# A change to a kernel

A Trainium2 kernel in Tile. Each change is traced through the code before it is run; then its result is given, and at the end why.

## The inputs

From the reference program:

~~~python
D_MODEL = 1024
BATCH = 1
SEQ = 2048
DEPTH = 1
GRID_W = 64
D_MIX = D_MODEL
D_ATT = D_MIX // 2
D_HG = D_MIX - D_ATT
ATT_HEADS = 8
ATT_HEAD_DIM = D_ATT // ATT_HEADS
HG_HEADS = 4
HG_HEAD_DIM = D_HG // HG_HEADS
WIN_ROWS_MAX = 8
WIN_COLS = 16
Q_BLOCK_W = 16
K_BLOCK_W = 32
HG_CHUNK = 64
IN_WIDTHS = (D_ATT, D_ATT, D_ATT, D_ATT, D_HG, D_HG, D_HG, D_HG, D_HG)
D_IN = sum(IN_WIDTHS)
LN_EPS = 1e-5
RMS_EPS = 1e-6
DEEPNORM_ALPHA = (2.0 * DEPTH) ** 0.25
DEEPNORM_BETA = (8.0 * DEPTH) ** -0.25
kernel_name = "hymba_natten_hgrn2_deepnorm_encoder"
_first_inputs = setup_inputs
_narrow_inputs = setup_inputs
~~~

The reference program's inputs, by name, type and shape:

~~~text
x: float32 [1, 2048, 1024]
w_in: float32 [1, 1024, 4608]
b_in: float32 [1, 4608]
rpb: float32 [1, 8, 15, 31]
lb_fwd_logits: float32 [2, 512]
lb_bwd_logits: float32 [2, 512]
hg_norm_gain: float32 [1, 512]
w_out: float32 [1, 1024, 1024]
b_out: float32 [1, 1024]
ln_gain: float32 [1, 1024]
ln_bias: float32 [1, 1024]
~~~

## The kernel

This version passes the check below. Parts that the changes do not touch are left out, as marked.

~~~python
from contextlib import ExitStack
import numpy as np
import concourse.bacc as _bacc
import concourse.bass as bass
import concourse.tile as tile
from concourse import mybir
from concourse.bass_utils import run_bass_kernel_spmd
from concourse.masks import make_identity
F32 = mybir.dt.float32
F32R = mybir.dt.float32r
I32 = mybir.dt.int32
U8 = mybir.dt.uint8
AF = mybir.ActivationFunctionType
ALU = mybir.AluOpType
P = 128
T = 2048
D = 1024
ROWS, COLS = 32, 64
TB = 512
NTB = T // TB
KT = D // P
ATT_HEADS, DH = 8, 64
HG_HEADS = 4
NCHUNK = 36
LEVELS = (1, 2, 4, 8, 16, 32, 64)
# ... lines 26 to 37 stand in the diff
NEG = -1e30
WIN_C0 = (0, 8, 24, 40)
WIN_W = (24, 32, 32, 24)
GROUP_RC = ((0, 1, 2), (1, 2, 3, 4), (3, 4, 5, 6), (5, 6, 7))
GROUP_VAR = (0, 1, 1, 2)
def _bias_index():
    out = {}
    for var, g in ((0, 0), (1, 1), (2, 3)):
        for j in range(4):
# ... lines 47 to 53 left out
            rs = np.clip(qr - 4, 0, ROWS - 8)[:, None]
            cs = np.clip(qc - 8, 0, COLS - 16)[:, None]
            ok = (kr >= rs) & (kr < rs + 8) & (kc >= cs) & (kc < cs + 16)
            dr = np.where(ok, kr[None, :] - qr[:, None] + 7, 0)
            dc = np.where(ok, kc[None, :] - qc[:, None] + 15, 0)
            out[var, j] = (dr, dc, ok)
    return out
def _build():
    nc = _bacc.Bacc("TRN2", target_bir_lowering=False, num_devices=1, dynamic_dma_scratch_size=4096)
    def din(name, shape):
        return nc.dram_tensor("in_%s_dram" % name, shape, F32, kind="ExternalInput").ap()
    x_in = din("x", (T, D))
# ... lines 66 to 73 stand in the diff
    wo_in = din("w_out", (KT, P, D))
    vec_in = din("vecs", (3, P, D))
    out = nc.dram_tensor("out_0_dram", (T, D), F32, kind="ExternalOutput").ap()
    with tile.TileContext(nc) as tc, ExitStack() as top:
        cp = top.enter_context(tc.tile_pool(name="consts", bufs=1))
        xwp = top.enter_context(tc.tile_pool(name="xw", bufs=16))
        wp = top.enter_context(tc.tile_pool(name="w", bufs=2))
        rawp = top.enter_context(tc.tile_pool(name="raw", bufs=5))
        hp = top.enter_context(tc.tile_pool(name="h", bufs=HB))
        pp = top.enter_context(tc.tile_pool(name="psum", bufs=2, space=bass.MemoryType.PSUM))
# ... lines 84 to 90 stand in the diff
            return hp.tile([P, TB], F32, tag="h", name=name)
        ident = cp.tile([P, P], F32, name="ident")
# ... lines 93 to 105 stand in the diff
                tc.add_manual_dep(i.ins, issued[0].ins.name, mybir.DependencyInfo(mybir.DependencyClass.NoSync, mybir.DependencyReason.DATA), reason="order")
            issued[0] = i
        def mm(out, lhsT, rhs, start, stop, **kw):
            in_order(nc.tensor.matmul(out, lhsT=lhsT, rhs=rhs, start=start, stop=stop, **kw))
        def transpose(out, in_):
            in_order(nc.tensor.transpose(out=out, in_=in_, identity=ident))
        last_split = [None]
        def after_x(i):
            tc.add_manual_dep(i.ins, last_split[0].ins.name, mybir.DependencyInfo(mybir.DependencyClass.NoSync, mybir.DependencyReason.DATA), reason="order")
        def split(dst, raw, scale=None):
            hi, lo = dst[:, 0], dst[:, 1]
            if scale is None:
                nc.scalar.copy(out=hi, in_=raw)
                last_split[0] = nc.vector.tensor_tensor(out=lo, in0=raw, in1=hi.bitcast(F32), op=ALU.subtract)
            else:
                nc.scalar.activation(hi, raw, AF.Copy, scale=scale)
                nc.vector.scalar_tensor_tensor(out=lo, in0=raw, scalar=scale, in1=hi.bitcast(F32), op0=ALU.mult, op1=ALU.subtract)
        def load_x(tb):
            tiles = []
            for kt in range(KT):
                raw = rawp.tile([P, TB], F32, tag="raw", name="xraw")
# ... lines 127 to 131 left out
        def warm():
            z = wk("AH", [P, 4, HC], F32).rearrange("p a b -> p (a b)")
            nc.vector.memset(z, 0.0)
            ps = ps_tile("ms", "warm")
            for _ in range(7):
                mm(ps[:, 0:256], z[:, 0:P], z, True, True)
        def first_loads():
            wa = wp.tile([P, 2, KT, P], F32R, tag="w", name="wt")
            wraw = [rawp.tile([P, KT // 2, P], F32, tag="raw", name="wraw") for _ in range(2)]
            tiles = [xwp.tile([P, 2, TB], F32R, tag="xw", name="xt") for _ in range(KT)]
            def half(o, kt, n):
                cs = slice(o * 256, o * 256 + 256)
                raw = h_tile("xraw").rearrange("p (k t) -> p k t", k=2)
# ... lines 145 to 147 left out
            for kt in range(0, KT, 2):
                part = wraw[kt // 4][:, kt % 4:kt % 4 + 2]
# ... lines 150 to 160 left out
        def load_w(c):
            w = wp.tile([P, 2, KT, P], F32R, tag="w", name="wt")
            for i in range(2):
                raw = rawp.tile([P, KT // 2, P], F32, tag="raw", name="wraw")
                nc.sync.dma_start(out=raw, in_=w_in[c, :, i * 4:i * 4 + 4])
                split(w[:, :, i * 4:i * 4 + 4], raw, 0.125 if c < 4 else None)
            return w
# ... lines 168 to 181 stand in the diff
        def evac_plain(ps, c, view=None):
            t = h_tile("hp")
            if view is None:
                nc.scalar.activation(t, ps, AF.Identity, bias=b_sb[:, c:c + 1])
            elif view == "q":
                nc.scalar.activation(t.rearrange("p (c r) -> p c r", r=8), ps.rearrange("p (r c) -> p c r", c=COLS), AF.Identity, bias=b_sb[:, c:c + 1])
# ... lines 188 to 194 left out
            t = h_tile("ht")
            nc.scalar.activation(t, ps, AF.Tanh, bias=bs_sb[:, c:c + 1], scale=0.5)
            return t
        def evac_silu(ps, c):
            t = evac_tanh(ps, c)
            u = h_tile("hu")
            nc.scalar.activation(u, ps, AF.Identity, bias=bs_sb[:, c:c + 1], scale=0.5)
            nc.vector.scalar_tensor_tensor(out=u, in0=t, scalar=1.0, in1=u, op0=ALU.add, op1=ALU.mult)
            return u
        def spill(t, name):
            d = dr.tile([P, t.shape[1]], F32, name=name)
            nc.gpsimd.dma_start(out=d, in_=t)
            return d
        def newton_rsqrt(x, n, name):
# ... lines 209 to 211 left out
            nc.vector.tensor_scalar(out=y.bitcast(I32), in0=a.bitcast(I32), scalar1=-1.0, scalar2=float(0x5F3759DF), op0=ALU.mult, op1=ALU.add)
            for _ in range(3):
                nc.vector.tensor_tensor(out=a, in0=y, in1=y, op=ALU.mult)
                nc.vector.scalar_tensor_tensor(out=a, in0=a, scalar=-0.5, in1=x, op0=ALU.mult, op1=ALU.mult)
                nc.vector.scalar_tensor_tensor(out=y, in0=a, scalar=1.5, in1=y, op0=ALU.add, op1=ALU.mult)
            return y
        cat = [[dr.tile([P, TB], F32, name="cat%d_%d" % (k, b)) for b in range(NTB)] for k in range(KT)]
# ... lines 219 to 247 stand in the diff
                if tb not in xts:
# ... lines 249 to 260 stand in the diff
            warm()
            ws[0, "q"], ws[0, "zf"], xts[0] = first_loads()
            first_consts()
            prepare(jobs[2])
            banks = [ps_tile("pj", "pj"), ps_tile("pj", "pj")]
            for o in range(2):
                cs = slice(o * 256, o * 256 + 256)
                for ps, what in zip(banks, ("q", "zf")):
# ... lines 269 to 274 left out
                    if o == 1:
                        gots[0][what, 0] = evac_plain(ps, 16) if what == "q" else evac_tanh(ps, 20)
                        yield 1
            for m, job in enumerate(jobs):
                if m < 2:
                    continue
                n, what, c, tb, key = job
                got = gots[n]
                after = jobs[m + 1:m + 2]
                prepare(job)
# ... lines 285 to 291 stand in the diff
                    ps = ps_tile("pj", "pj")
                    for kt in range(KT):
                        for i, (a, b) in enumerate(((0, 0), (1, 0), (0, 1))):
                            mm(ps, w[:, a, kt], xt[kt][:, b], kt == 0 and i == 0, kt == KT - 1 and i == 2)
                            if not (kt == KT - 1 and i == 2):
                                yield 1
# ... lines 298 to 354 stand in the diff
            return bass.AP(tensor=a.tensor, offset=a.offset, ap=ap)
        class HG:
            def __init__(self):
                self.rings = {}
            def next(self, tag):
                t, n = self.rings.get(tag) or (wk(tag, [P, 4, P]), 0)
# ... lines 361 to 367 stand in the diff
            for d, t in ((0, tf), (1, tbk)):
                nc.vector.tensor_scalar(out=PP[:, d], in0=t, scalar1=fb[:, d, u:u + 1], scalar2=fa[:, d, u:u + 1], op0=ALU.mult, op1=ALU.add)
                nc.scalar.activation(ST[:, 3 * d], t, AF.Identity, bias=fb[:, d, u:u + 1], scale=fn[:, d, u:u + 1])
            ks = wk("ks", [P, TB], F32)
            nc.vector.tensor_tensor(out=ks, in0=ST[:, 0], in1=ST[:, 3], op=ALU.add)
            yield 1
            nc.vector.tensor_tensor(out=ST[:, 2], in0=q, in1=PP[:, 0], op=ALU.mult)
            nc.vector.tensor_tensor(out=ST[:, 1], in0=q, in1=PP[:, 1], op=ALU.mult)
# ... lines 376 to 378 left out
            def score(pl, km, qm):
                for c in range(4):
                    for e in range(2):
                        cs = slice(c * P + e * HC, c * P + e * HC + HC)
# ... lines 383 to 388 left out
            def visit():
                banks = [ps_tile("ms", "plev").rearrange("p (i c t) -> p i c t", i=2, c=4) for _ in range(2)]
# ... lines 391 to 396 left out
                done = list(zip(held, places))
                held.clear()
                return done
            def collect(done):
                for (l, km, qm), pl in done:
                    if l is None:
                        nc.vector.tensor_tensor(out=AH, in0=pl, in1=idh.unsqueeze(1).to_broadcast([P, 4, HC]), op=ALU.mult)
                    elif km is not None:
                        nc.vector.copy_predicated(AH, masks[:, l].unsqueeze(1).to_broadcast([P, 4, HC]), pl)
                    else:
                        nc.scalar.copy(out=A[0:HC, :, HC:P], in_=pl[0:HC])
                        nc.scalar.copy(out=A[HC:P, :, 0:HC], in_=pl[HC:P])
                        nc.vector.tensor_copy(out=A[0:HC, :, 0:HC], in_=AH[0:HC])
                        nc.vector.tensor_copy(out=A[HC:P, :, HC:P], in_=AH[HC:P])
            held.append((None, ks, q))
            yield 1
# ... lines 413 to 418 stand in the diff
                    qm = wk("qm", [P, TB], F32)
                    nc.scalar.copy(out=qm.rearrange("p (n h b) -> p n h b", h=2, b=B), in_=mix(ST, 1, 2, B, 0, TB))
                    held.append((l, km, qm))
                else:
                    held.append((l, None, None))
                done = visit() if len(held) == 4 else ()
# ... lines 425 to 437 left out
            dec = wk("dec", [P, 2, 4], F32)
# ... lines 439 to 441 left out
                pk = ps_tile("ms", "pk")
# ... lines 443 to 448 left out
            pu = ps_tile("ms", "pu").rearrange("p (c t) -> p c t", c=4)
            for c in range(4):
                mm(pu[:, c], kts[0][:, c], vt[:, c], True, True)
            pub = ps_tile("ms", "pub").rearrange("p (c t) -> p c t", c=4)
            for c in range(4):
                mm(pub[:, c], kts[1][:, c], vt[:, c], True, True)
            ub = wk("ub", [P, 4, P], F32)
            nc.scalar.copy(out=ub, in_=pub)
            yield 1
            po = ps_tile("ms", "po").rearrange("p (c t) -> p c t", c=4)
            S = st.Sf
            for c in range(4):
                mm(po[:, c], A[:, c], vt[:, c], c == 0, S is None and c == 0, skip_group_check=True)
            for c in range(4):
                if S is not None:
                    mm(po[:, c], ST[:, 2, c * P:(c + 1) * P], S, False, True, skip_group_check=True)
                Sn = st.next("Sf")
                if S is None:
                    nc.vector.tensor_copy(out=Sn, in_=pu[:, c])
                else:
                    nc.vector.scalar_tensor_tensor(out=Sn, in0=S, scalar=dec[:, 0, c:c + 1], in1=pu[:, c], op0=ALU.mult, op1=ALU.add)
                S = Sn
                yield 0.25
# ... lines 472 to 478 stand in the diff
            hi = 4 if S is not None else 3
            pb = ps_tile("ms", "pb").rearrange("p (c t) -> p c t", c=4)
            for c in (3, 2, 1, 0):
                if S is not None:
                    mm(pb[:, c], Qg[:, c * P:(c + 1) * P], S, True, True)
                    Sn = st.next("Sb")
                    nc.vector.scalar_tensor_tensor(out=Sn, in0=S, scalar=r["dec"][:, 1, c:c + 1], in1=ub[:, c], op0=ALU.mult, op1=ALU.add)
                    S = Sn
                else:
                    S = ub[:, c]
                yield 0.25
            st.Sb = S
            nc.vector.tensor_tensor(out=op[:, 0:hi], in0=op[:, 0:hi], in1=pb[:, 0:hi], op=ALU.add)
            for c in range(4):
                nc.scalar.activation(pb[:, c], op[:, c], AF.Square, accum_out=ms[:, tb, c:c + 1])
        def hg_norm(rs, ms):
# ... lines 495 to 509 stand in the diff
            st = HG()
            st.Sb = None
            if half == 0:
                st.Sf = None
                for tb in (0, 1):
                    r = yield from hg_phase1(u, tb, h, st)
                    dk = cp.tile([P, 2, 4], F32, name="dk%d_%d" % (u, tb))
                    nc.vector.tensor_copy(out=dk, in_=r["dec"])
                    hg_saved[u, tb] = dict(
# ... lines 519 to 525 stand in the diff
                    ahead()
                    yield TAIL
                return
            st.Sf = st.next("Sf")
            nc.sync.dma_start(out=st.Sf, in_=hg_saved[u])
            rs = {}
            for tb in (2, 3):
                rs[tb] = yield from hg_phase1(u, tb, h, st)
            ms = wk("ms", [P, NTB, 4])
            def fetch(tb):
                s = hg_saved[u, tb]
                Qg = h_tile("rQg")
                nc.sync.dma_start(out=Qg, in_=s["Qg"])
                ub = wk("ub", [P, 4, P], F32)
                nc.sync.dma_start(out=ub.rearrange("p a b -> p (a b)"), in_=s["ub"])
# ... lines 541 to 548 stand in the diff
                yield from hg_back(tb, rs[tb], st, ms)
            hg_norm(rs, ms)
            if ahead is not None:
# ... lines 552 to 558 stand in the diff
        def att_unit(half, u, h, ahead):
            if half == 0:
                rc0, nrc, groups = 0, 3, (0,)
                srcs = {}
                att_saved[u] = dict(
                    q=spill(h["q", 1], "sq%d" % u),
                    k1=spill(h["k", 1], "sk%d" % u),
                    k0=spill(h["k", 0][:, 256:512], "sk0%d" % u))
            else:
                rc0, nrc, groups = 1, 7, (1, 2, 3)
                srcs = {}
# ... lines 570 to 576 stand in the diff
                nc.sync.dma_start(out=t0[:, 0:256], in_=s["k0"])
                t1 = h_tile("r1k")
                nc.sync.dma_start(out=t1, in_=s["k1"])
# ... lines 580 to 582 left out
            KK = [wk("ST", [P, 7, 256], F32R) for _ in range(2)]
# ... lines 584 to 595 left out
            def part(n, rc):
                if (n, rc) in srcs:
                    return srcs[n, rc]
                return h[n, rc // 2][:, (rc % 2) * 256:(rc % 2) * 256 + 256]
            def prep_k(rc):
                i = rc - rc0
                k = part("k", rc)
                for hd, own, other in ((0, A, Bh), (1, Bh, A)):
                    nc.scalar.copy(out=KK[hd][own, i], in_=k[own])
# ... lines 605 to 610 stand in the diff
                for j0, step, n, dc in ((1, 1, P, WIN_C0[2] - WIN_C0[1]), (0, 3, 4 * WIN_W[0], WIN_C0[3] - WIN_C0[0])):
                    a = src[4 * WIN_C0[j0]:4 * WIN_C0[j0] + n, e0:e0 + P]
                    ap = bass.AP(tensor=a.tensor, offset=a.offset, ap=[list(a.ap[0]), [dc * 4 * a.ap[0][0], 2], list(a.ap[-1])])
                    nc.sync.dma_start(out=V[i][0:n, j0:j0 + step + 1:step], in_=ap)
            items = [(j, g) for g in groups for j in range(4)]
            state = {}
            table = [None, None, 0]
            def scores(j, g):
# ... lines 619 to 623 left out
                    nc.sync.dma_start(out=bt[:, :, 0:nk], in_=bias_in[u, GROUP_VAR[g], j, :, :, 0:nk])
                    table[:2] = [(GROUP_VAR[g], j), bt]
                bt = table[1]
# ... lines 627 to 633 stand in the diff
                for hd in range(2):
                    s = ss[hd]
                    sb = wk("ub", [P, 512])
                    nm = wk("nm", [P, 1], F32)
                    with tc.high_priority(offset=PRIO):
                        nc.vector.tensor_tensor_reduce(out=sb[:, 0:nk], in0=s[:, 0:nk], in1=bt[:, hd, 0:nk], scale=-1.0, scalar=3e38, op0=ALU.add, op1=ALU.min, accum_out=nm)
                        nc.scalar.activation(sb[:, 0:nk], sb[:, 0:nk], AF.Exp, bias=nm, scale=-1.0, accum_out=sums[:, hd:hd + 1])
# ... lines 641 to 644 left out
            def turn(j, g):
                nch, n = len(GROUP_RC[g]), 4 * WIN_W[j]
                PTs = []
                for hd in range(2):
                    sb = state[j, g][hd]
                    pt = ps_tile("ms", "ptr")
# ... lines 651 to 658 left out
                po = ps_tile("ms", "pov")
# ... lines 660 to 671 left out
            def prep(g):
                if g not in QS:
                    prep_q(g)
                    for rc in GROUP_RC[g]:
                        if rc not in ready:
                            ready.add(rc)
                            prep_k(rc)
# ... lines 679 to 687 stand in the diff
                    if i < len(items):
                        prep(items[i][1])
# ... lines 690 to 703 stand in the diff
                        weigh(*items[i - 4])
                    yield 1
            return (lambda: prep(groups[0])), main
        ATT_WEIGHT = {0: 3 * 7, 1: 3 * 15}
        def gate_consts():
            lb_sb = cp.tile([P, 2, 2, HG_HEADS], F32, name="lb_sb")
# ... lines 710 to 734 left out
            for l in range(len(LEVELS)):
# ... lines 736 to 741 left out
                pf = wk("mx", [P, 1])
                nc.vector.tensor_copy(out=pf, in_=sp_)
                nc.vector.tensor_scalar(out=eqs[:, l], in0=shf, scalar1=pf, scalar2=None, op0=ALU.is_equal)
            nc.vector.tensor_copy(out=idh, in_=eqs[:, 0])
# ... lines 746 to 764 stand in the diff
                nc.sync.dma_start(out=raw, in_=wo_in[kt, :, dh * 512:(dh + 1) * 512])
                t = xwp.tile([P, 2, 512], F32R, tag="xw", name="wo")
                split(t, raw)
                wo[kt, dh] = t
        def out_loads():
            load_wo(0)
# ... lines 771 to 786 stand in the diff
            for kt in range(KT):
                raw = rawp.tile([P, TB], F32, tag="raw", name="craw")
                nc.sync.dma_start(out=raw, in_=cat[kt][tb])
                hi = hp.tile([P, TB], F32R, tag="h", name="chi")
                nc.scalar.copy(out=hi, in_=raw)
# ... lines 792 to 798 left out
                ct.append((hi, lo))
            return ct
        fill = all_fillers()
        pos = 0
        def advance(to):
            nonlocal pos
            while pos + 1 <= to:
# ... lines 806 to 814 stand in the diff
            ahead = None
            if n + 1 < len(todo) and todo[n + 1][1] == "att":
                def ahead():
                    need = [(w, 2 * todo[n + 1][0] + i) for w in "qk" for i in range(2 if n + 2 < len(todo) else 1)]
                    if n + 1 in begun or any(k not in gots[n + 1] for k in need):
# ... lines 820 to 824 left out
            early, main = att_unit(half, u, gots[n], ahead)
            begun[n] = main()
            early()
        for n, (half, kind, u) in enumerate(todo):
            if n not in begun:
                begin(n)
            weight = (HG_WEIGHT if kind == "hg" else ATT_WEIGHT)[half]
# ... lines 832 to 838 stand in the diff
                advance(start + (end - start) * seen / weight)
                for d in list(deferred):
                    d[0] -= w
                    if d[0] <= 0:
                        deferred.remove(d)
                        d[1]()
            assert abs(seen - weight) < 1e-6, (kind, half, seen)
# ... lines 846 to 852 stand in the diff
        nc.sync.dma_start(out=vec01[:, 0], in_=vec_in[0])
        pairs = {}
        def load_pair(k):
            if (k // 2) % 2 == 0:
                t = wk("ST", [P, 2, D])
            else:
                t = wp.tile([P, 2, D], F32, tag="w", name="xpair")
# ... lines 860 to 869 left out
        def normalise(rs):
            n = len(rs)
            last = rs[-1][1] == T - P
            halves = (slice(0, 512), slice(512, D))
            mv = wk("mv", [P, 2, 2])
# ... lines 875 to 877 left out
            nc.scalar.activation(root, mv[:, 0:n, 1], AF.Sqrt, bias=eps)
            va = wk("nmr", [P, 2])[:, 0:n]
            nc.vector.tensor_scalar(out=va, in0=mv[:, 0:n, 1], scalar1=LN_EPS, scalar2=None, op0=ALU.add)
            def centre(i, cs):
                r = rs[i][0]
                nc.vector.scalar_tensor_tensor(out=r[:, cs], in0=r[:, cs], scalar=mv[:, i, 0:1], in1=vec01[:, 1, cs], op0=ALU.subtract, op1=ALU.mult)
            def store(i, cs, queue):
# ... lines 885 to 895 stand in the diff
            nc.vector.reciprocal(out=rstd, in_=root)
# ... lines 897 to 903 stand in the diff
                for k, queue in enumerate((nc.scalar, nc.sync)):
                    store(i, slice(cs.start + 256 * k, cs.start + 256 * k + 256), queue)
        for tb in range(NTB):
            ct = first_half[0] if tb == 0 else ct_next
            if tb + 1 < NTB:
                ct_next = load_cat(tb + 1, CLO)
            waiting = []
            for tt in range(4):
                k = (4 * tb + tt) // 2
                if tt % 2 == 0 and k + 2 < 2 * NTB:
                    load_pair(k + 2)
                r = pairs[k][:, tt % 2]
                r0 = tb * TB + tt * P
                cuts = (0, 512, 768, 1024) if r0 == T - P else (0, 512, 1024)
                stats = wk("stats", [P, 4, 6])
# ... lines 919 to 926 stand in the diff
                        for kt in range(KT):
                            for a, b in ((0, 0), (0, 1), (1, 0)):
                                mm(ps, ct[kt][a][:, tt * P:(tt + 1) * P], wo[kt, dh][:, b, o:o + c1 - c0], n == 0, n == 3 * KT - 1)
                                n += 1
                        with tc.high_priority(offset=1000):
                            nc.vector.tensor_tensor(out=r[:, cs], in0=r[:, cs], in1=ps, op=ALU.add)
                    for s0 in range(c0, c1, cuts[-1] - cuts[-2]):
                        nc.vector.bn_stats(out=stats[:, s0 // (cuts[-1] - cuts[-2])], in_=r[:, s0:s0 + cuts[-1] - cuts[-2]])
                stats = stats[:, 0:D // (cuts[-1] - cuts[-2])]
                waiting.append((r, r0, stats))
                if len(waiting) == 2 or (tb == NTB - 1 and tt >= 2):
# ... lines 938 to 940 left out
def kernel(x, w_in, b_in, rpb, lb_fwd_logits, lb_bwd_logits, hg_norm_gain, w_out, b_out, ln_gain, ln_bias):
    x = np.asarray(x)
    w_in, b_in, rpb = np.asarray(w_in), np.asarray(b_in), np.asarray(rpb)
# ... lines 944 to 946 left out
    x2 = np.ascontiguousarray(x[0])
    bias = np.full((4, 3, 4, P, 2, 512), NEG, np.float32)
    for (var, j), (dr, dc, ok) in _bias_index().items():
        t = np.where(ok[None], rpb[0][:, dr, dc], np.float32(NEG))
        bias[:, var, j, :, :, :t.shape[2]] = t.reshape(4, 2, P, -1).transpose(0, 2, 1, 3)
    lb = np.stack([np.asarray(lb_fwd_logits), np.asarray(lb_bwd_logits)])
    arrays = {
# ... lines 954 to 964 stand in the diff
        "gain": np.ascontiguousarray(np.asarray(hg_norm_gain)[0].reshape(HG_HEADS, P).T),
        "w_out": np.ascontiguousarray(np.asarray(w_out)[0]).reshape(KT, P, D),
        "vecs": np.ascontiguousarray(np.stack([
            np.broadcast_to(np.asarray(a)[0], (P, D)) for a in (b_out, ln_gain, ln_bias)])),
    }
    r = run_bass_kernel_spmd(nc, [{"in_%s_dram" % k: v for k, v in arrays.items()}], core_ids=[0])
    return r.results[0]["out_0_dram"].reshape(1, T, D)
~~~

## The check

Each version is built for the chip and then run in the instruction-level simulator with its race detector on. The run must end, and the outputs must be finite and agree with the reference within bounds. A version can fail by a data race, a semaphore race, a deadlock, NaN or inf, wrong values, a read of memory that it has not written, or a refusal by the build. The simulator fills memory that was never written with NaN and refuses most reads of bytes that still belong to an earlier tile. Tile gives a tile its slot at its first write; tiles of one tag take their slots in the order in which the code first writes them, while other ready work may be reordered; a deadlock over slots is found when the kernel is built.

## Change 1, to the kernel above

~~~diff
--- before.py
+++ after.py
@@ -26,12 +26,12 @@
 HC = 64
 BUFS = dict(
     ST=3, PP=1, PX=1, ks=2, km=4, qm=4, A=2, kt=2, ub=6, op=6, AH=1, dec=6, Sf=1, Sb=1, ms=2,
-    hgry=2, hgra=2, sums=3, rs=3, mx=4, nm=4, stats=4, mv=2, va=2, nmr=2, bvg=2, lny=2, lna=2)
+    hgry=2, hgra=2, sums=3, rs=3, mx=4, nm=4, stats=4, mv=2, va=2, nmr=2, lny=2, lna=2)
 NEWTON = dict(hgr=16, ln=2)
 HB = 17
 PRIO = 30
 V_TAGS = ("kt", "kt", "Sf", "Sb", "A", "A", "ks")
-V_COLS = ((28, 32), (29, 33), (30, 34), (31, 35), (8, 9), (10, 11))
+V_COLS = ((28, 29, 30, 31), (8, 9, 10, 11))
 ALPHA = 2.0 ** 0.25
 LN_EPS = 1e-5
 RMS_EPS = 1e-6
@@ -66,8 +66,8 @@
     xT_in = din("xT", (KT, P, T))
     w_in = din("w_in", (NCHUNK, P, KT, P))
     b_in = din("b_in", (P, NCHUNK))
-    wv_in = din("w_v", (6, 4, P, 2, 2 * P))
-    bvg_in = din("b_vg", (HG_HEADS, P, 2 * P))
+    wv_in = din("w_v", (2, KT, P, 4 * P))
+    bv_in = din("b_v", (P, 4 * P))
     bias_in = din("rpb", (4, 3, 4, P, 2, 512))
     lb_in = din("lb", (P, 2, 2, HG_HEADS))
     gain_in = din("gain", (P, HG_HEADS))
@@ -84,7 +84,7 @@
         wkp = top.enter_context(tc.tile_pool(name="wk", bufs=1))
         dr = top.enter_context(tc.tile_pool(name="dram", bufs=1, space=bass.MemoryType.DRAM))
         def ps_tile(tag, name):
-            return pp.tile([P, 512], F32, tag=tag, name=name, bufs={"pj": 2, "ms": 6}[tag])
+            return pp.tile([P, 512], F32, tag=tag, name=name, bufs={"pj": 2, "pv": 2, "ms": 4}[tag])
         def wk(tag, shape, dtype=F32):
             return wkp.tile(shape, dtype, tag=tag, name=tag, bufs=BUFS[tag])
         def h_tile(name):
@@ -93,13 +93,14 @@
         b_sb = cp.tile([P, NCHUNK], F32, name="b_sb")
         bs_sb = cp.tile([P, NCHUNK], F32, name="bs_sb")
         gain_sb = cp.tile([P, HG_HEADS], F32, name="gain_sb")
+        bv_sb = cp.tile([P, 4 * P], F32, name="bv_sb")
         def first_consts():
             make_identity(nc, ident)
             nc.sync.dma_start(out=b_sb, in_=b_in)
             nc.vector.tensor_scalar(out=bs_sb, in0=b_sb, scalar1=0.5, scalar2=None, op0=ALU.mult)
             nc.vector.tensor_scalar(out=b_sb[:, 0:4], in0=b_sb[:, 0:4], scalar1=0.125, scalar2=None, op0=ALU.mult)
             nc.sync.dma_start(out=gain_sb, in_=gain_in)
-            nc.vector.tensor_scalar(out=gain_sb, in0=gain_sb, scalar1=0.5, scalar2=None, op0=ALU.mult)
+            nc.sync.dma_start(out=bv_sb, in_=bv_in)
         issued = [None]
         def in_order(i):
             if issued[0] is not None:
@@ -168,14 +169,14 @@
         def fetch_v(idx, i):
             raws = []
             for o in range(2):
-                raw = rawp.tile([P, 2, 2 * P], F32, tag="raw", name="vraw")
+                raw = rawp.tile([P, 4 * P], F32, tag="raw", name="vraw")
                 nc.sync.dma_start(out=raw, in_=wv_in[idx, 2 * i + o])
                 raws.append(raw)
             return raws
         def place_v(raws):
-            w = wp.tile([P, 2, KT // 2, 2 * P], F32R, tag="w", name="wv")
+            w = wp.tile([P, 2, 2, 4 * P], F32R, tag="w", name="wv")
             for o, raw in enumerate(raws):
-                split(w[:, :, 2 * o:2 * o + 2], raw)
+                split(w[:, :, o], raw)
             return w
         def nat(ap):
             return ap.rearrange("p (r c) -> p r c", c=COLS)
@@ -219,29 +220,37 @@
         units = [("hg", u) for u in range(4)] + [("att", u) for u in range(4)]
         todo = [(half, kind, u) for half in range(2) for kind, u in units]
         xts = {}
-        def unit_jobs(n):
-            half, kind, u = todo[n]
+        def half_jobs(half):
             tbs = (0, 1) if half == 0 else (2, 3)
-            if kind == "hg":
-                cols = [("q", 16 + u), ("zf", 20 + u), ("zb", 24 + u), ("vg", u)]
-            elif u % 2 == 0:
-                cols = [("q", u), ("k", 4 + u), ("v2", 4 + u // 2), ("g", 12 + u)]
-            else:
-                cols = [("q", u), ("k", 4 + u), ("g", 12 + u)]
-            if n == len(todo) - 1:
-                return [(n, what, c, tb, (n, what, tb)) for part in (cols[:2], cols[2:]) for tb in tbs for what, c in part]
-            jobs = [(n, what, c, tb, (n, what)) for what, c in cols for tb in tbs]
-            if n in (0, 8):
-                jobs[1], jobs[2] = jobs[2], jobs[1]
-            if n == 7:
-                jobs[-3], jobs[-2] = jobs[-2], jobs[-3]
-            return jobs
-        PAIRED = ("vg", "v2")
+            first = 8 * half
+            def both(u, *whats):
+                hg = {"q": 16, "zf": 20, "zb": 24, "g": 32}
+                att = {"q": 0, "k": 4, "g": 12}
+                return [(first + u, what, (hg[what] + u) if u < 4 else (att[what] + u - 4), tb, (first + u, what))
+                        for what in whats for tb in tbs]
+            def wide(what, tb):
+                return [(first, what, WIDE.index(what), tb, (what, tb))]
+            jobs = both(0, "q", "zf", "zb")
+            jobs[1], jobs[2] = jobs[2], jobs[1]
+            jobs += wide("v4", tbs[0]) + wide("v4", tbs[1]) + both(0, "g")
+            for u in (1, 2, 3):
+                jobs += both(u, "q", "zf", "zb", "g")
+            jobs += wide("a4", tbs[0]) + both(4, "q", "k") + wide("a4", tbs[1]) + both(4, "g")
+            jobs += both(5, "q", "k", "g") + both(6, "q", "k", "g")
+            end = both(7, "q", "k", "g")
+            if half == 0:
+                end[3], end[4] = end[4], end[3]
+                return jobs + end
+            end = [end[i] for i in (0, 2, 1, 3, 4, 5)]
+            return jobs + [(n, what, c, tb, (n, what, tb)) for n, what, c, tb, _ in end]
+        WIDE = ("v4", "a4")
         def job_size(job):
-            return 48 if job[1] in PAIRED else 24
+            return 96 if job[1] in WIDE else 24
+        done = set()
+        vhg = [dr.tile([P, HG_HEADS, 4, P], F32, name="vh%d" % tb) for tb in range(NTB)]
         vtok = {(p, rc): dr.tile([4 * COLS, 2 * P], F32, name="vt%d_%d" % (p, rc)) for p in range(2) for rc in range(8)}
         def projections():
-            jobs = [job for n in range(len(todo)) for job in unit_jobs(n)]
+            jobs = half_jobs(0) + half_jobs(1)
             ws, raws = {}, {}
             def prepare(job):
                 n, what, c, tb, key = job
@@ -249,12 +258,8 @@
                     xts[tb] = load_x(tb)
                 if key in ws:
                     return
-                if what in PAIRED:
+                if what in WIDE:
                     ws[key] = [place_v(fetch_v(c, 0))]
-                    if what == "vg":
-                        bias = wk("bvg", [P, 2 * P])
-                        nc.sync.dma_start(out=bias, in_=bvg_in[c])
-                        ws[key].append(bias)
                     raws[key] = fetch_v(c, 1)
                 else:
                     ws[key] = load_w(c)
@@ -285,7 +290,7 @@
                 if m == len(jobs) - 1:
                     out_loads()
                 xt = xts[tb]
-                if what not in PAIRED:
+                if what not in WIDE:
                     for job2 in after:
                         prepare(job2)
                     w = ws[key]
@@ -298,57 +303,51 @@
                     if what in ("zf", "zb"):
                         got[what, tb] = evac_tanh(ps, c)
                     elif what == "g":
-                        got[what, tb] = evac_silu(ps, c)
+                        g = evac_silu(ps, c)
+                        if n < 4:
+                            g = spill(g, "sg%d_%d" % (n, tb))
+                        elif n < 8 and tb == 1:
+                            g = spill(g, "sga%d" % (n - 4))
+                        got[what, tb] = g
                     elif todo[n][1] == "hg":
                         got[what, tb] = evac_plain(ps, c)
                     else:
                         got[what, tb] = evac_plain(ps, c, what)
                     yield 1
                     continue
-                if key in raws:
-                    ws[key].insert(1, place_v(raws.pop(key)))
-                if what == "vg":
-                    bias = ws[key][2].unsqueeze(1)
-                    v = h_tile("hv").rearrange("p (c e) -> p c e", c=4)
-                    g = h_tile("hg").rearrange("p (c e) -> p c e", c=4)
-                banks = [ps_tile("pj", "pv"), ps_tile("pj", "pv")]
-                for i in range(2):
-                    for bank in range(2):
-                        ps = banks[bank]
-                        for t in range(2):
-                            tok = (2 * bank + t) * P
-                            for kt in range(KT // 2):
-                                for o, (a, b) in enumerate(((0, 0), (0, 1), (1, 0))):
-                                    last = i == 1 and kt == KT // 2 - 1 and o == 2
-                                    mm(ps[:, t * 2 * P:(t + 1) * 2 * P], xt[4 * i + kt][:, b, tok:tok + P], ws[key][i][:, a, kt],
-                                       i == 0 and t == 0 and kt == 0 and o == 0, last, skip_group_check=True)
-                                    if (kt * 3 + o) % 2 and not (last and t == 1):
-                                        yield 1
-                        if i == 1:
-                            pe = ps.rearrange("p (t h e) -> p t h e", t=2, h=2)
-                            if what == "vg":
-                                for dst, o in ((v, 0), (g, 1)):
-                                    nc.vector.tensor_tensor(
-                                        out=dst[:, 2 * bank:2 * bank + 2], in0=pe[:, :, o],
-                                        in1=bias[:, :, o * P:(o + 1) * P].to_broadcast([P, 2, P]), op=ALU.add)
-                            else:
-                                st = h_tile("hv2").rearrange("p (i e) -> p i e", i=2)
-                                nc.scalar.copy(out=st.rearrange("p i e -> p (i e)"), in_=ps)
-                                to = vtok[c - 4, 2 * tb + bank].rearrange("(c i r) e -> r c i e", i=2, r=2)
-                                for r in range(2):
-                                    nc.gpsimd.dma_start(out=to[r], in_=st[r * COLS:(r + 1) * COLS])
-                            if bank == 0:
-                                yield 1
-                    if i == 0 and after and after[0][4] != key:
+                order = ("pj", "pv", "pv", "pj")
+                banks = [ps_tile(order[t], "pv") for t in range(4)]
+                for i in range(4):
+                    if i < 3:
+                        ws[key].append(place_v(raws.pop(key)))
+                        if i < 2:
+                            raws[key] = fetch_v(c, i + 2)
+                    else:
                         for job2 in after:
                             prepare(job2)
-                if what == "vg":
-                    t = h_tile("ht")
-                    g = g.rearrange("p c e -> p (c e)")
-                    nc.scalar.activation(t, g, AF.Tanh, scale=0.5)
-                    nc.vector.scalar_tensor_tensor(out=g, in0=t, scalar=1.0, in1=g, op0=ALU.add, op1=ALU.mult)
-                    got["v", tb], got["g", tb] = v, g
-                yield 1
+                    w = ws[key][i]
+                    for t, ps in enumerate(banks):
+                        for kt in range(2):
+                            for o, (a, b) in enumerate(((0, 0), (0, 1), (1, 0))):
+                                last = i == 3 and kt == 1 and o == 2
+                                mm(ps, xt[2 * i + kt][:, b, t * P:(t + 1) * P], w[:, a, kt], i == 0 and kt == 0 and o == 0, last)
+                                if not last:
+                                    yield 1
+                        if i < 3:
+                            continue
+                        st = h_tile("hv")
+                        if what == "v4":
+                            nc.vector.tensor_tensor(out=st, in0=ps, in1=bv_sb, op=ALU.add)
+                            nc.gpsimd.dma_start(out=vhg[tb][:, :, t], in_=st.rearrange("p (u e) -> p u e", u=HG_HEADS))
+                        else:
+                            nc.scalar.copy(out=st, in_=ps)
+                            for p in range(2):
+                                to = vtok[p, 2 * tb + t // 2].rearrange("(c i r) e -> r i c e", i=2, r=2)
+                                for r in range(2):
+                                    nc.gpsimd.dma_start(out=to[r, t % 2], in_=st[r * COLS:(r + 1) * COLS, p * 2 * P:(p + 1) * 2 * P])
+                        if t == 3:
+                            done.add((what, tb))
+                        yield 1
         def mix(t, left, right, B, lo, n):
             a = t[:, left, lo:lo + n]
             ap = [list(a.ap[0]), [2 * B, n // (2 * B)], [(right - left) * TB + B, 2], [1, B]]
@@ -361,7 +360,7 @@
                 self.rings[tag] = t, n + 1
                 return t[:, n % 4]
         def hg_phase1(u, tb, h, st):
-            q, tf, tbk, vt = h["q", tb], h["zf", tb], h["zb", tb], h["v", tb]
+            q, tf, tbk = h["q", tb], h["zf", tb], h["zb", tb]
             ST = wk("ST", [P, 4, TB], F32)
             PP = wk("PP", [P, 2, TB], F32)
             PX = wk("PX", [P, 2, TB], F32)
@@ -413,6 +412,11 @@
             off, n = 0, TB
             Pl = PP[:, :, :]
             for l, B in enumerate(LEVELS):
+                if B == 8:
+                    assert ("v4", tb) in done, (u, tb, pos, done)
+                    vt = h_tile("rv")
+                    nc.sync.dma_start(out=vt, in_=vhg[tb][:, u])
+                    vt = vt.rearrange("p (c e) -> p c e", c=4)
                 if B < HC:
                     km = wk("km", [P, TB], F32)
                     nc.scalar.copy(out=km.rearrange("p (n h b) -> p n h b", h=2, b=B), in_=mix(ST, 0, 3, B, 0, TB))
@@ -472,7 +476,7 @@
             st.Sf = S
             op = wk("op", [P, 4, P], F32)
             nc.scalar.copy(out=op, in_=po)
-            return dict(Qg=ST[:, 1], ub=ub, op=op, dec=dec, g=h["g", tb])
+            return dict(Qg=ST[:, 1], ub=ub, op=op, dec=dec)
         def hg_back(tb, r, st, ms):
             op, ub, Qg = r["op"], r["ub"], r["Qg"]
             S = st.Sb
@@ -495,15 +499,14 @@
             nc.vector.tensor_scalar(out=ms, in0=ms, scalar1=1.0 / P, scalar2=RMS_EPS, op0=ALU.mult, op1=ALU.add)
             inv = newton_rsqrt(ms.rearrange("p b c -> p (b c)"), 4 * NTB, "hgr")
             for tb in (3, 2, 1, 0):
-                op, g = rs[tb]["op"], rs[tb]["g"]
-                for c in range(4):
-                    nc.vector.scalar_tensor_tensor(out=op[:, c], in0=op[:, c], scalar=inv[:, 4 * tb + c:4 * tb + c + 1], in1=g[:, c * P:(c + 1) * P], op0=ALU.mult, op1=ALU.mult)
-        def hg_gate(u, tb, r):
+                op = rs[tb]["op"]
+                nc.vector.tensor_tensor(out=op, in0=op, in1=inv[:, 4 * tb:4 * tb + 4].unsqueeze(2).to_broadcast([P, 4, P]), op=ALU.mult)
+        def hg_gate(u, tb, r, g):
             pt = ps_tile("ms", "pt")
             for c in range(4):
                 transpose(pt[:, c * P:(c + 1) * P], r["op"][:, c])
-            nc.scalar.activation(r["g"], pt, AF.Copy, scale=gain_sb[:, u:u + 1])
-            nc.gpsimd.dma_start(out=cat[4 + u][tb], in_=r["g"])
+            nc.vector.scalar_tensor_tensor(out=g, in0=pt, scalar=gain_sb[:, u:u + 1], in1=g, op0=ALU.mult, op1=ALU.mult)
+            nc.gpsimd.dma_start(out=cat[4 + u][tb], in_=g)
         hg_saved = {}
         deferred = []
         def hg_unit(half, u, h, ahead):
@@ -519,7 +522,6 @@
                         Qg=spill(r["Qg"], "sQg%d_%d" % (u, tb)),
                         ub=spill(r["ub"].rearrange("p a b -> p (a b)"), "sub%d_%d" % (u, tb)),
                         op=spill(r["op"].rearrange("p a b -> p (a b)"), "sop%d_%d" % (u, tb)),
-                        g=spill(r["g"], "sg%d_%d" % (u, tb)),
                         dec=dk)
                 hg_saved[u] = spill(st.Sf, "sS%d" % u)
                 if ahead is not None:
@@ -541,8 +543,9 @@
                 op = wk("op", [P, 4, P], F32)
                 nc.sync.dma_start(out=op.rearrange("p a b -> p (a b)"), in_=s["op"])
                 g = h_tile("rg")
-                nc.sync.dma_start(out=g, in_=s["g"])
-                rs[tb] = dict(Qg=Qg, ub=ub, op=op, g=g, dec=s["dec"])
+                nc.sync.dma_start(out=g, in_=gots[u]["g", tb])
+                h["g", tb] = g
+                rs[tb] = dict(Qg=Qg, ub=ub, op=op, dec=s["dec"])
             for tb in (3, 2, 1, 0):
                 if tb > 1:
                     fetch(tb - 2)
@@ -552,7 +555,7 @@
                 ahead()
                 yield TAIL
             for i, tb in enumerate((3, 2, 1, 0)):
-                deferred.append([4.5 + 0.5 * i, lambda tb=tb: hg_gate(u, tb, rs[tb])])
+                deferred.append([4.5 + 0.5 * i, lambda tb=tb: hg_gate(u, tb, rs[tb], h["g", tb])])
         TAIL = 7
         HG_WEIGHT = {0: 24, 1: 24 + 4}
         att_saved = {}
@@ -570,7 +573,7 @@
                 s = att_saved[u]
                 def reload(n):
                     t = h_tile("r" + n)
-                    nc.sync.dma_start(out=t, in_=s[n])
+                    nc.sync.dma_start(out=t, in_=s[n] if n in s else gots[4 + u]["g", 1])
                     h[n, 1] = t
                 reload("q")
                 t0 = h_tile("r0k")
@@ -605,6 +608,7 @@
                     nc.vector.tensor_tensor(out=KK[hd][other, i], in0=k[own], in1=KK[hd][own, i].bitcast(F32), op=ALU.subtract)
             def load_v(rc):
                 i = rc - rc0
+                assert ("a4", rc // 2) in done
                 V[i] = wk(V_TAGS[i], [P, 4, P])
                 src = vtok[u // 2, rc]
                 e0 = (u % 2) * P
@@ -627,7 +631,8 @@
                 sums = wk("sums", [P, 2], F32)
                 rs = wk("rs", [P, 2], F32)
                 sbs = []
-                ss = [ps_tile("ms", "S"), ps_tile("ms", "S")]
+                tag = "pv" if ("a4", 3) in done and j % 2 == 0 else "ms"
+                ss = [ps_tile(tag, "S"), ps_tile(tag, "S")]
                 for hd in range(2):
                     for i, qx in enumerate(QS[g][hd]):
                         mm(ss[hd][:, 0:nk], qx[:, j * P:(j + 1) * P], KK[hd][:, i0:i0 + nch, c0:c0 + n], i == 0, i == 1)
@@ -679,9 +684,7 @@
             def there(g):
                 return ("q", g) in h and all((("k", rc) in srcs) or (("k", rc // 2) in h) for rc in GROUP_RC[g])
             def main():
-                if half == 0:
-                    att_saved[u]["g"] = spill(h["g", 1], "sga%d" % u)
-                else:
+                if half == 1:
                     reload("g")
                 placed = set()
                 for i in range(len(items) + 3):
@@ -690,14 +693,14 @@
                         scores(*items[i])
                         if i + 2 < len(items) and there(items[i + 2][1]):
                             prep(items[i + 2][1])
-                        for rc in GROUP_RC[items[i][1]]:
-                            if rc not in placed:
-                                placed.add(rc)
-                                load_v(rc)
                     if ahead is not None and i >= len(items) - 1:
                         ahead()
                     yield 1
                     if 0 <= i - 2 < len(items):
+                        for rc in GROUP_RC[items[i - 2][1]]:
+                            if rc not in placed:
+                                placed.add(rc)
+                                load_v(rc)
                         turn(*items[i - 2])
                     yield 1
                     if 0 <= i - 4 and i % 2 == 0:
@@ -746,19 +749,17 @@
             for l in range(len(LEVELS) - 1):
                 nc.vector.tensor_tensor(out=masks[:, l], in0=eqs[:, l + 1], in1=eqs[:, l], op=ALU.subtract)
             return masks, idh, fa, fb, fn
-        LEAD, EXTRA = 36, 48
         gots = [{} for _ in todo]
-        sizes = [sum(job_size(job) for job in unit_jobs(n)) for n in range(len(todo))]
-        ends = np.cumsum(sizes)
-        goals = [ends[n + 1] + LEAD + (EXTRA if kind == "att" and u % 2 == 0 else 0) for n, (half, kind, u) in enumerate(todo[:-1])]
-        goals.append(ends[-1] + 96)
-        first = ends[12] - LEAD // 2
-        goals[11:15] = [first + (goals[-1] - first) * i // 4 for i in range(4)]
+        total = sum(job_size(job) for half in range(2) for job in half_jobs(half))
+        half = total // 2
+        marks = [240, 540, 772, 1004, 1240, 1425, 1610, 1795]
+        marks += [half + 250, half + 540, half + 770, half + 1000, half + 1232, half + 1396, half + 1555, half + 1714, total + 144]
         def all_fillers():
             yield from projections()
             yield from out_first()
         wo = {}
         first_half = []
+        early = {}
         def load_wo(dh):
             for kt in range(KT):
                 raw = rawp.tile([P, 512], F32, tag="raw", name="woraw")
@@ -771,16 +772,18 @@
             first_half.append(load_cat(0))
         def out_first():
             ct = first_half[0]
-            for tt in range(4):
+            for dh, tt in ((0, 0), (0, 1), (0, 2), (0, 3), (1, 0), (1, 1)):
+                if (dh, tt) == (0, 2):
+                    load_wo(1)
                 ps = ps_tile("pj", "yp0")
                 for kt in range(KT):
                     for i, (a, b) in enumerate(((0, 0), (0, 1), (1, 0))):
-                        mm(ps, ct[kt][a][:, tt * P:(tt + 1) * P], wo[kt, 0][:, b], kt == 0 and i == 0, kt == KT - 1 and i == 2)
+                        mm(ps, ct[kt][a][:, tt * P:(tt + 1) * P], wo[kt, dh][:, b], kt == 0 and i == 0, kt == KT - 1 and i == 2)
                         if not (kt == KT - 1 and i == 2):
                             yield 1
                 y = h_tile("yh")
                 nc.scalar.copy(out=y, in_=ps)
-                first_half.append(y)
+                early[dh, tt] = y
                 yield 1
         def load_cat(tb, tags=None):
             ct = []
@@ -806,9 +809,9 @@
                 if next(fill, None) is None:
                     break
                 pos += 1
-        advance(ends[0])
+        advance(144)
         masks, idh, fa, fb, fn = gate_consts()
-        advance(ends[0] + LEAD)
+        advance(marks[0])
         begun = {}
         def begin(n):
             half, kind, u = todo[n]
@@ -832,7 +835,7 @@
             if kind == "hg" and todo[n + 1][1] == "att":
                 weight += TAIL
             start = pos
-            end = goals[n]
+            end = marks[n + 1]
             seen = 0.0
             for w in begun[n]:
                 seen += w
@@ -846,7 +849,6 @@
             advance(end)
         assert not deferred
         advance(1 << 30)
-        load_wo(1)
         CLO = ("km", "qm", "ub", "op", "kt", "Sf", "A", "op")
         vec01 = wk("ST", [P, 2, D])
         vec2 = wk("PP", [P, D])
@@ -885,11 +887,11 @@
                 r, r0, _ = rs[i]
                 nc.vector.scalar_tensor_tensor(out=r[:, cs], in0=r[:, cs], scalar=rstd[:, i:i + 1], in1=vec2[:, cs], op0=ALU.mult, op1=ALU.add)
                 queue.dma_start(out=out[r0:r0 + P, cs], in_=r[:, cs])
-            early = [(i, cs) for i in range(n) for cs in halves]
+            now = [(i, cs) for i in range(n) for cs in halves]
             late = []
             if last:
-                early, late = early[:-1], [early[-1]]
-            for i, cs in early:
+                now, late = now[:-1], [now[-1]]
+            for i, cs in now:
                 centre(i, cs)
             rstd = wk("lny", [P, 2])[:, 0:n]
             a = wk("lna", [P, 2])[:, 0:n]
@@ -897,7 +899,7 @@
             nc.vector.tensor_tensor(out=a, in0=rstd, in1=rstd, op=ALU.mult)
             nc.vector.scalar_tensor_tensor(out=a, in0=a, scalar=-0.5, in1=va, op0=ALU.mult, op1=ALU.mult)
             nc.vector.scalar_tensor_tensor(out=rstd, in0=a, scalar=1.5, in1=rstd, op0=ALU.add, op1=ALU.mult)
-            for i, cs in early:
+            for i, cs in now:
                 store(i, cs, nc.sync)
             for i, cs in late:
                 centre(i, cs)
@@ -919,8 +921,8 @@
                 for c0, c1 in zip(cuts, cuts[1:]):
                     dh, o = c0 // 512, c0 % 512
                     cs = slice(c0, c1)
-                    if tb == 0 and dh == 0:
-                        nc.vector.tensor_tensor(out=r[:, cs], in0=r[:, cs], in1=first_half[1 + tt], op=ALU.add)
+                    if tb == 0 and (dh, tt) in early:
+                        nc.vector.tensor_tensor(out=r[:, cs], in0=r[:, cs], in1=early[dh, tt], op=ALU.add)
                     else:
                         ps = ps_tile("pj", "yp")[:, 0:c1 - c0]
                         n = 0
@@ -954,11 +956,8 @@
         "x": x2,
         "xT": np.ascontiguousarray(x2.T).reshape(KT, P, T),
         "w_in": np.ascontiguousarray(w_in[0].reshape(KT, P, NCHUNK, P).transpose(2, 1, 0, 3)),
-        "w_v": np.stack([
-            w_in[0].reshape(KT // 2, 2, P, NCHUNK, P)[:, :, :, list(c)].transpose(0, 2, 1, 3, 4).reshape(KT // 2, P, 2, 2 * P)
-            for c in V_COLS]),
-        "b_vg": np.stack([
-            np.broadcast_to(b_in[0].reshape(NCHUNK, P)[list(c)].reshape(2 * P), (P, 2 * P)) for c in V_COLS[:HG_HEADS]]),
+        "w_v": np.stack([w_in[0].reshape(KT, P, NCHUNK, P)[:, :, list(c)].reshape(KT, P, 4 * P) for c in V_COLS]),
+        "b_v": np.ascontiguousarray(np.broadcast_to(b_in[0].reshape(NCHUNK, P)[list(V_COLS[0])].reshape(4 * P), (P, 4 * P))),
         "b_in": np.ascontiguousarray(b_in[0].reshape(NCHUNK, P).T),
         "rpb": bias,
         "lb": np.ascontiguousarray(lb.reshape(2, 2, HG_HEADS, P).transpose(3, 0, 1, 2)),
~~~

### Trace

1. The diff, hunk by hunk.
 - Constants: `BUFS` loses `bvg`; `V_COLS` becomes two groups of four column blocks.
 - Inputs: `wv_in` is (2, 8, P, 512); `bvg_in` becomes `bv_in` (P, 512).
 - PSUM: tags `pj` 2, new `pv` 2, `ms` falls from 6 to 4.
 - `first_consts`: new constant `bv_sb`, loaded by DMA; the halving of `gain_sb` goes.
 - `fetch_v`/`place_v`: raw tiles [P, 512], weight tile [P, 2, 2, 512].
 - Job list: `half_jobs`, `WIDE`, `job_size` 96, an outer set `done`, DRAM tiles `vhg`.
 - `projections`: gates go through `evac_silu` and are spilled; wide jobs use four banks, two `pj` and two `pv`, store to `vhg` or `vtok`, and add to `done`.
 - `hg_phase1`: `vt` no longer comes from `h`; at `B == 8` an assert on `done`, then a reload from `vhg`.
 - `hg_norm`, `hg_gate`, `fetch`: the gate is multiplied after the transpose.
 - Attention: assert in `load_v`, `pv` tag for some scores, later placing of V, reload of the gate.
 - Schedule: `marks` replaces `goals`; `out_first` makes six early tiles; the tail uses `early`/`now`.
 - Host arrays: `w_v` and `b_v`.

2. PSUM total: 2 + 2 + 4 = 8 tiles of [P, 512] F32, 2 KiB each, one bank each. That is the 8 banks per partition that the Trainium skill's PSUM page gives, so the total fits.

3. Do four `ms` slots suffice in `hg_phase1`? `pu` lives through the chain of `Sn`, `pub` is copied to `ub` before a yield, and `po` is read by `nc.scalar.copy(out=op, in_=po)`. With a deferred `hg_gate` tile `pt` in between, at most four are live, and `pt` is read by the instruction after its transposes. Nothing printed needs a fifth.

4. Wide job operands. `place_v` writes `w[:, :, o]`, shape [P, 2, 512], and `split` uses `dst[:, 0]` and `dst[:, 1]`, each [P, 512], against raw [P, 512]. The matmul takes `w[:, a, kt]`, 512 columns, which is one bank. `wv_in[idx, 2 * i + o]` reaches index 7 at i = 3, matching KT = 8. Shapes agree.

5. Raw bookkeeping. `prepare` sets `ws[key]` to one placed tile and `raws[key]` to fetch 1. At i = 0 fetch 1 is placed and fetch 2 issued; at i = 1 fetch 2 is placed and fetch 3 issued; at i = 2 fetch 3 is placed. `ws[key][3]` exists at i = 3. The `w` tag has two slots: placing index i+1 comes before the matmuls of i, while index i-1 has all its readers earlier in the code. Closed by that order.

6. Gate constant. Previously v and g were raw with g·(tanh+1) and the gain was halved. `evac_silu` forms u = 0.5·(ps) plus the `bs_sb` bias, then (tanh + 1)·u, so the half is already inside it and dropping the halving is consistent. `bv_sb` is added only to v, with columns 28..31 in `V_COLS[0]`. The gate columns are 32 + u, as `"g": 32` says.

7. When does the first HG unit start? Jobs for unit 0 are `both(0, "q", "zf", "zb")`, 6 × 24 = 144 steps, then `wide("v4", 0)`, 4 × 4 × 6 = 96 steps. `marks[0]` is 240. The last bank (t = 3, i = 3) reaches `done.add((what, tb))` just before its `yield 1`. After `advance(240)` the outer set therefore holds ("v4", 0). The schedule meets the intent of the assert.

8. Question: which `done` does the assert in `hg_phase1` read? The new lines are
 `if B == 8:` and `assert ("v4", tb) in done, (u, tb, pos, done)`,
 inside `for l, B in enumerate(LEVELS):`. A few lines below in the same loop body, unchanged by the diff, stands
 `done = visit() if len(held) == 4 else ()`.
 That assignment is in the body of `hg_phase1` itself, at the loop's indentation, not in the nested `visit`. In Python an assignment anywhere in a function makes the name local throughout it. A `nonlocal done` in an unprinted line cannot rescue it: the diff leaves those lines untouched, and in the version before the diff shows the outer `done` only as an added line.

9. The local value by hand. Before the loop, `held.append((None, ks, q))` gives length 1, `held` being otherwise fed by the loop. l = 0 (B = 1) appends: length 2, `done = ()`. l = 1 (B = 2): length 3, `done = ()`. l = 2 (B = 4): length 4, `visit()` returns `list(zip(held, places))`, four pairs ((l, km, qm), place), and `held` is cleared. At l = 3, B = 8, the name is bound, so no UnboundLocalError arises.

10. Membership at l = 3. ("v4", 0) is compared with pairs such as ((None, ks, q), place). The first element is a string against a tuple, unequal, so each comparison is False. If unseen lines 425 to 437 emptied `done`, the result is still False: those lines predate the key "v4" and are not in the diff. The assert fails for u = 0, tb = 0, whatever the outer set holds.

11. Is this reached on every path? The main loop's first item is ("hg", 0) in half 0, whose `hg_unit` runs `yield from hg_phase1(u, tb, h, st)` for tb 0. The keys it needs from `h` are q, zf and zb for tb 0, made within the first 144 steps. The levels loop has no branch around B = 8. The AssertionError is raised while the instructions are being traced, before any scheduling or simulation.

12. Remaining places, briefly. `load_v` asserts on `done` too, but no assignment to that name is printed in `att_unit` or `load_v`, so it would read the outer set. `early` is rebound at the outer level by `early, main = att_unit(...)`, but that line sits inside `begin`, which makes it local there; `normalise` was renamed to `now`, and `early[dh, tt]` stays the dictionary. The new `hg_gate` reads one tensor, `pt`, from PSUM and `g` from SBUF on VectorE, within the one PSUM input the Trainium skill allows.

13. Weighing. The shadowed `done` is certain and is met while the kernel is being built, ahead of any hazard of slots or ordering. No program results, so races and numeric faults cannot appear. The forecast is that the build stops with the assertion in `hg_phase1` at `B == 8`, which belongs with a refusal by the build.

Verdict before the run: the build refuses it (chance of passing: 3 in 100).

### Result

The version was refused by the build.

~~~text
AssertionError: (0, 0, 302, [((None, AP(tensor=Tile(name='ks_759', shape=VecI64([128, 512]), dtype=dt.float32, base_partition=0, manual_sbuf_range=None, manual_base_name=None, donated_from=None), offset=0, ap=[[512, 128], [1, 512]], const_val=None, runtime_checks=(), dep_tracking_offset=None), AP(tensor=Tile(name='hp_350', shape=VecI64([128, 512]), dtype=dt.float32, base_partition=0, manual_sbuf_range=None, manual_base_name=None, donated_from=None), offset=0, ap=[[512, 128], [1, 512]], const_val=None, runtime_checks=(), dep_tracking_offset=None)), AP(tensor=Tile(name='plev_860', shape=VecI64([128, 512]), dtype=dt.float32, base_partition=0, manual_sbuf_range=None, manual_base_name=None, donated_from=None), offset=0, ap=[[512, 128], [64, 4], [1, 64]], const_val=None, runtime_checks=(), dep_tracking_offset=None)), ((0, AP(tensor=Tile(name='km_812', shape=VecI64([128, 512]), dtype=dt.float32
  line 946, in kernel: nc = _build()
  line 840, in _build: for w in begun[n]:
  line 518, in hg_unit: r = yield from hg_phase1(u, tb, h, st)
  line 416, in hg_phase1: assert ("v4", tb) in done, (u, tb, pos, done)
~~~

## Trying a fix

Steps 8 to 10 found it: the assert in `hg_phase1` reads that function's own `done`. The message's (0, 0, 302, ...) is u, tb and pos, and the cut list holds `visit()`'s pairs. A repair must give the record of finished wide jobs a name that no local takes.

~~~diff
--- before.py
+++ after.py
@@ -247,5 +247,5 @@
         def job_size(job):
             return 96 if job[1] in WIDE else 24
-        done = set()
+        wide_done = set()
         vhg = [dr.tile([P, HG_HEADS, 4, P], F32, name="vh%d" % tb) for tb in range(NTB)]
         vtok = {(p, rc): dr.tile([4 * COLS, 2 * P], F32, name="vt%d_%d" % (p, rc)) for p in range(2) for rc in range(8)}
@@ -347,5 +347,5 @@
                                     nc.gpsimd.dma_start(out=to[r, t % 2], in_=st[r * COLS:(r + 1) * COLS, p * 2 * P:(p + 1) * 2 * P])
                         if t == 3:
-                            done.add((what, tb))
+                            wide_done.add((what, tb))
                         yield 1
         def mix(t, left, right, B, lo, n):
@@ -414,5 +414,5 @@
             for l, B in enumerate(LEVELS):
                 if B == 8:
-                    assert ("v4", tb) in done, (u, tb, pos, done)
+                    assert ("v4", tb) in wide_done, (u, tb, pos, wide_done)
                     vt = h_tile("rv")
                     nc.sync.dma_start(out=vt, in_=vhg[tb][:, u])
@@ -609,5 +609,5 @@
             def load_v(rc):
                 i = rc - rc0
-                assert ("a4", rc // 2) in done
+                assert ("a4", rc // 2) in wide_done
                 V[i] = wk(V_TAGS[i], [P, 4, P])
                 src = vtok[u // 2, rc]
@@ -632,5 +632,5 @@
                 rs = wk("rs", [P, 2], F32)
                 sbs = []
-                tag = "pv" if ("a4", 3) in done and j % 2 == 0 else "ms"
+                tag = "pv" if ("a4", 3) in wide_done and j % 2 == 0 else "ms"
                 ss = [ps_tile(tag, "S"), ps_tile(tag, "S")]
                 for hd in range(2):
~~~

All five uses move to `wide_done`, so `visit()`'s result can no longer hide the record. The job for ("v4", 0) ends at step 240 and the message's pos is 302, so the first assert should hold; ("v4", 1) ends at 336, before tb 1 reaches B = 8. No tile or instruction is added. The risk is a second fault so far hidden: four `ms` banks, the `h` slots with six early tiles, or the schedule in `marks`. Chance of passing: 66 in 100.

The patched version passed the check.

The run confirms the cure: the assert stands and now reads the outer record. It was not run on a chip. The patch is names only and gives up nothing. "A repair must give the record of finished wide jobs a name that no local takes" is too strict: renaming the local `done` in `hg_phase1` would also do. The forecast's "ends at step 240" rests partly on left-out yields. No run tested the renames in `load_v` and `scores` alone.

## Why change 1 failed

A name assigned anywhere in a Python function, and not declared `nonlocal` or `global` there, is local throughout it. Here the assignment is the old line `done = visit() if len(held) == 4 else ()`. It was harmless before the change, because the diff first adds the outer `done` and the lines that read it from nested functions.

The trace in hindsight. The forecast was right. Step 8 decided it by setting the new assert beside the old assignment to the same name; step 9's count gave the list that the message prints, and step 10 the failed membership.

Step 1 is too broad in one place: the code spills only the gates with `n < 4` and, for `n` from 4 to 7, those of `tb == 1`; the other gates stay in their tiles. Nothing in the forecast rests on that. Step 7's total, 144 + 96 = 240, recounts, though the first two jobs' yields lie partly in left-out lines; the message's `pos` is later than that. Step 10's doubt, whether unseen lines empty `done`, is settled: the list was not empty.

Step 3's count of live `ms` tiles rests partly on left-out lines; the failing run does not test it, but the patched version keeps the four slots and passes. Step 12's clearance of `early` is borne out, since the patched version carries the same lines. Its reading of `done` in `load_v` was never reached in the failing run, and the patched version renames it there.

To carry over. When a change adds an outer variable that nested functions read, search each such function, and any function between it and the outer one, unchanged lines included, for an assignment or other binding of that name (a parameter or loop target counts too), and work out what the local holds where the new line reads it.
